# A change to a kernel

A Trainium2 kernel in raw Bass. Each change is traced through the code before it is run; then its result is given, and at the end why.

## The inputs

From the reference program:

~~~python
D_MODEL = 1024
BATCH = 1
SEQ = 1024
DEPTH = 1
CHUNK = 64
HEAD_DIM = 64
SWA_Q_HEADS = 8
SWA_KV_HEADS = 2
SWA_GROUP = SWA_Q_HEADS // SWA_KV_HEADS
SWA_WIDTH = SWA_Q_HEADS * HEAD_DIM
SWA_KV_WIDTH = SWA_KV_HEADS * HEAD_DIM
SWA_WINDOW = 128
SWA_WINDOW_CHUNKS = SWA_WINDOW // CHUNK
SB_HEADS = 8
SB_WIDTH = SB_HEADS * HEAD_DIM
SB_BLOCK = 128
ROPE_THETA = 10000.0
LN_EPS = 1e-5
DEEPNORM_ALPHA = (2.0 * DEPTH) ** 0.25
DEEPNORM_BETA = (8.0 * DEPTH) ** -0.25
COL_SIZES = (SWA_WIDTH, SWA_KV_WIDTH, SWA_KV_WIDTH, SWA_WIDTH,
             SB_WIDTH, SB_WIDTH, SB_WIDTH, SB_WIDTH,
             D_MODEL, D_MODEL)
IN_WIDTH = sum(COL_SIZES)
kernel_name = "hybrid_swa_sink_stickbreaking_gated_deepnorm"
_drawn_inputs = setup_inputs
def setup_inputs(seed: int = 0) -> dict:
    key = jax.random.key(seed)
    ks = jax.random.split(key, 9)
    f32 = jnp.float32
    x = jax.random.normal(ks[0], (BATCH, SEQ, D_MODEL), f32)
    w_in = jax.random.normal(ks[1], (DEPTH, D_MODEL, IN_WIDTH), f32) * D_MODEL ** -0.5
    b_in = 0.02 * jax.random.normal(ks[2], (DEPTH, IN_WIDTH), f32)
    sinks = 0.5 * jax.random.normal(ks[3], (DEPTH, SWA_Q_HEADS), f32)
    w_up_a = jax.random.normal(ks[4], (DEPTH, SWA_WIDTH, D_MODEL), f32) * (SWA_WIDTH ** -0.5) * DEEPNORM_BETA
    w_up_b = jax.random.normal(ks[5], (DEPTH, SB_WIDTH, D_MODEL), f32) * (SB_WIDTH ** -0.5) * DEEPNORM_BETA
    w_out = jax.random.normal(ks[6], (DEPTH, D_MODEL, D_MODEL), f32) * (D_MODEL ** -0.5) * DEEPNORM_BETA
    ln_g = 1.0 + 0.02 * jax.random.normal(ks[7], (DEPTH, D_MODEL), f32)
    ln_b = 0.02 * jax.random.normal(ks[8], (DEPTH, D_MODEL), f32)
    return {"x": x, "w_in": w_in, "b_in": b_in, "sinks": sinks, "w_up_a": w_up_a,
            "w_up_b": w_up_b, "w_out": w_out, "ln_g": ln_g, "ln_b": ln_b}
def setup_inputs(seed=0):
    import zlib
    import numpy as np
    out = dict(_drawn_inputs(seed))
    spreads = {}
    factors = {'b_in': 8.0, 'sinks': 8.0, 'w_up_a': 4.056, 'ln_g': 2.862, 'ln_b': 2.991}
    for name, (base, spread) in spreads.items():
        noise = np.random.default_rng([zlib.crc32(name.encode()), seed]).standard_normal(out[name].shape)
        drawn = base * np.exp(spread * noise) if base else spread * noise
        out[name] = __import__('jax').numpy.asarray(drawn.astype(out[name].dtype))
    for name, factor in factors.items():
        out[name] = (out[name] * factor).astype(out[name].dtype)
    return out
~~~

## The kernel

This version passes the check below. Parts that the changes do not touch are left out, as marked.

~~~python
from contextlib import ExitStack
import numpy as np
import concourse.bass as bass
from concourse import mybir
F32 = mybir.dt.float32
F32R = mybir.dt.float32r
ACT = mybir.ActivationFunctionType
ALU = mybir.AluOpType
AX_X = mybir.AxisListType.X
P = 128
SEQ = 1024
D = 1024
HD = 64
KT = D // P
SB = SEQ // P
HALF = 512
CHUNK = 64
NCHUNK = SEQ // CHUNK
GROUP = 4
PAIRS = 4
# ... lines 21 to 31 left out
PER_PAIR = 5
STEPS = PER_PAIR * PAIRS
ORDER = (1, 2, 6, 5, 7, 3, 4)
NP = len(ORDER)
# ... lines 36 to 39 left out
STEP_END = STEP_0 + 2 * NP * PAIRS
LAST_PAIR = NP * (N_PAIRS - 1)
UP_PAIRS = KT // 2
ALL_PAIRS = N_PAIRS + UP_PAIRS
ALL_PRODUCTS = NP * ALL_PAIRS
LAST_UP = NP * (ALL_PAIRS - 1)
# ... lines 46 to 52 left out
GATE_SLOT = {(0, 0): 0, (1, 0): 1, (0, 1): 2, (1, 1): 3}
# ... lines 54 to 76 left out
    return sum(len(parts(i)) for i in range(s))
# ... lines 78 to 80 left out
        for _, at, n in parts(s):
# ... lines 82 to 87 left out
    return sum(len(weight_pieces(i)) for i in range(s)) + sum(h < half for h, _, _ in weight_pieces(s))
# ... lines 89 to 91 left out
    at = STEP_0 + 2 * NP * (s // PER_PAIR) + 3 * (s % PER_PAIR)
# ... lines 93 to 106 left out
def ring_order():
    order = []
    for s in range(STEPS + 2):
# ... lines 110 to 113 left out
        if s < STEPS and s % PER_PAIR == 1:
# ... lines 115 to 117 left out
RING_AT = {key: i for i, key in enumerate(RING)}
def ring_count(i, outputs):
    return sum((kind == "o") == outputs for kind, _, _ in RING[:i])
OUT_ORDER = (tuple((n, i) for n in (1, 2, 6) for i in range(GROUP))
             + ((5, 0), (5, 1), (3, 0), (5, 2), (3, 1), (5, 3), (3, 2), (3, 3))
             + ((7, 0), (7, 1), (4, 0), (7, 2), (4, 1), (7, 3), (4, 2), (4, 3)))
OUT_PARTS = {1: ("A11", "B11"), 2: ("A12", "B21"), 6: ("s2", "t2"), 5: ("s1", "t1"), 3: ("s4", "B22"),
             7: ("s3", "t3"), 4: ("A22", "t4")}
# ... lines 126 to 140 stand in the diff
    return OUT_ORDER.index((n, i)) + 1
def mma3(pe, out, w_hi, w_lo, x_hi, x_lo, first, last, goes_on=False):
    pe.matmul(out, w_hi, x_hi, start=first, stop=False, skip_group_check=goes_on)
    pe.matmul(out, w_hi, x_lo, start=False, stop=False, skip_group_check=goes_on)
    return pe.matmul(out, w_lo, x_hi, start=False, stop=last, skip_group_check=goes_on)
def build(nc, xt, xn, w, bias, cos, sin, sinks, ln_g, ln_b, out):
    with ExitStack() as ctx:
        def sb(name, shape, dt=F32, where=ctx):
            return where.enter_context(nc.sbuf_tensor(name, shape, dt))
        def sem(name):
            return ctx.enter_context(nc.semaphore(name))
        def halves(t):
            return t.rearrange("p (a b) -> p a b", a=2)
# ... lines 154 to 160 stand in the diff
            wo_r = sb("wo_r", [P, 2, D], F32, raw_low)
        x_hi = sb("x_hi", [P, KT, SEQ], F32R)
        x_lo = sb("x_lo", [P, KT, SEQ], F32R)
        t_ops = sb("t_ops", [P, 3, 2, 4, HALF], F32R)
# ... lines 165 to 167 left out
        w_x = sb("w_x", [P, HALF])
        v_t = sb("v_t", [P, SEQ])
        o_b0 = sb("o_b0", [P, SEQ])
        tmp = sb("tmp", [P, 2, HALF])
# ... lines 172 to 211 left out
        def sig_g(p):
            return halves(qs[(p + 1) % 2])
        w_t = [k[:].rearrange("p h t -> p (h t)").rearrange("p (k h t) -> p k h t", h=2, t=P) for k in keep]
        with ExitStack() as u:
            o_t = sb("o_t", [P, KT, SEQ], F32, u)
            raw_c = sb("raw_c", [P, D], F32, u)
            sig_m = sb("sig_m", [P, 8, HALF], F32, u)
            raw_d = sb("raw_d", [P, D], F32, u)
        rows = (raw[:, 0, :], raw[:, 1, :], raw_c[:], raw_d[:])
        g_bc = sig_m[:, 4:6, :].rearrange("p a b -> p (a b)")
        b_bc = sig_m[:, 6:8, :].rearrange("p a b -> p (a b)")
        sig_d = nc.dram_tensor("sig_d", (KT, 2, P, SEQ), F32, kind="Internal").ap()
        up_sum_d = {n: nc.dram_tensor(f"up_sum{n}_d", (P, UP_PAIRS, HALF), F32, kind="Internal").ap()
# ... lines 225 to 230 stand in the diff
        z_both = ps[:, 2:6, :].rearrange("p (h a) b -> p h (a b)", h=2)
        def quarter(t, kh, nh):
            return t[:, 4 * kh:4 * kh + 4, half(nh)]
        op_hi = [quarter(x_hi, kh, nh) for kh, nh in ((0, 0), (1, 0), (1, 1), (0, 1))]
        op_lo = [quarter(x_lo, kh, nh) for kh, nh in ((0, 0), (1, 0), (1, 1), (0, 1))]
# ... lines 236 to 253 left out
        def up_sum(t, ab):
            if t < 3:
                return halves(((v_t, o_b0), (raw_c, raw_d))[t - 1][ab])
# ... lines 257 to 263 left out
            return t[OPERAND[ORDER[pos]]][:, 2 * ab:2 * ab + 2, :]
        def out_tile(name):
            slot = OUT_SLOT[name]
# ... lines 267 to 282 stand in the diff
        def out_bank(i, second):
            return ps[:, i if second else 4 + i, :]
        def made_row(s, h):
            if s < GROUP:
                return rows[s][:, half(h)]
            return sig_m[:, s - GROUP, :] if h else o_t[:, s, half(0)]
# ... lines 289 to 312 left out
        def block_at(sp, m, nh):
            if sp in Q_PAIRS:
                return qa[sp][:, 8 * nh:8 * nh + 8, m, :]
            if sp in G_PAIRS:
                slot = GATE_SLOT[m, nh]
# ... lines 318 to 329 left out
        x_in = [sem(f"x_in{k}") for k in range(2 * KT)]
        raw_in = [sem(f"raw_in{i}") for i in range(2)]
        wo_in = [sem(f"wo_in{i}") for i in range(KT // 2)]
# ... lines 333 to 351 left out
        t_lo = {t: sem(f"t_lo{t}") for t in range(1, 5)}
        half_set = (t_hi[3], 2)
        def counted(late, n):
            return late[0], late[1] + n
        part_hi, part_lo, w_sum, product_done = sem("part_hi"), sem("part_lo"), sem("w_sum"), sem("product_done")
# ... lines 357 to 362 left out
        z_done, keep_set, beta_set = sem("z_done"), sem("keep_set"), sem("beta_set")
        kq_hi, kq_lo = sem("kq_hi"), sem("kq_lo")
        keep_cut, beta_cut, scanned, w_ready = sem("keep_cut"), sem("beta_cut"), sem("scanned"), sem("w_ready")
        turned, turned_out, o_done, o_set = sem("turned"), sem("turned_out"), sem("o_done"), sem("o_set")
# ... lines 367 to 369 left out
        o_back, gate_in, ga_sig, ga_mul, ga_set = (
            [sem(f"o_back{k}") for k in range(KT)], sem("gate_in"), sem("ga_sig"), sem("ga_mul"), sem("ga_set"))
        oh_done, ol_done = sem("oh_done"), sem("ol_done")
        u_raw = {t: sem(f"u_raw{t}") for t in range(1, 5)}
        up_mul, m_set = sem("up_mul"), sem("m_set")
# ... lines 375 to 380 stand in the diff
            sem("r_set"), sem("ln_chain"), sem("ln_var"), sem("ln_std"),
            sem("ln_nb"), sem("ln_norm"), sem("ln_out"))
        ln_gain, ln_last = sem("ln_gain"), sem("ln_last")
        block = ctx.enter_context(nc.Block())
        def wait_block(eng, i, m, nh):
            if (m, nh) == (1, 0):
                eng.wait_ge(bank_read, NP * i + 7)
            else:
                eng.wait_ge(block_sum, 3 * i + BLOCKS.index((m, nh)) + 1)
        def rope_at(i, b):
            return ROPE_ORDER.index((i, b))
        twos = NCHUNK // 2
        @block.sync
        def _(sp):
# ... lines 395 to 403 left out
            def load_up(q):
# ... lines 405 to 413 left out
                if which in up_sum_d:
                    src = up_sum_d[which][:, j, :]
                else:
                    src = w[UP_0 + 2 * j + (which == 4)][:, half(which != 1)]
                sp.dma_start(up_raw(q), src).then_inc(up_in[n % UP_RAWS], 16)
            def swap_halves(i, b):
                m, nh = BLOCKS[b]
                wait_block(sp, i, m, nh)
                if i == Q_PAIRS[0] and b == 0:
                    sp.wait_ge(t_lo[2], 2)
                    sp.wait_ge(t_lo[4], 2)
# ... lines 425 to 435 left out
            def window_store(j):
                sp.wait_ge(oa_free, j + 1)
                sp.dma_start(o_d[0:GROUP][:, :, P * j:P * (j + 1)].rearrange("a p t -> p a t"),
                             oa_st[:, j % 2]).then_inc(oa_out[j % 2], 16)
            def merge_gate_store(i, m, nh):
# ... lines 441 to 443 left out
                else:
                    sp.wait_ge(block_sig, 3 * (i - MG_PAIR) + BLOCKS.index((m, nh)) + 1)
                sp.dma_start(sig_d[i - MG_PAIR, m][:, half(nh)], block_at(i, m, nh)).then_inc(sig_out[at], 16)
            def output_back(k):
                if k == 0:
                    sp.wait_ge(o_done, STEPS)
                    sp.wait_ge(o_set, SB * PAIRS)
# ... lines 451 to 457 stand in the diff
                        sp.wait_ge(gate_out[slot], 16 * len(G_PAIRS))
                    for nh in range(2):
                        sp.wait_ge(sig_out[4 + nh], 16)
                else:
                    sp.wait_ge(ga_set, a)
# ... lines 463 to 476 stand in the diff
                    sp.wait_ge(block_sum, up_block_sums(j, 1))
                elif j > 0:
                    sp.wait_ge(up_mul, 4 * (j - 1) + b + 1)
                if j == 0:
                    for i in {0: (0, 1, 2, 3), 1: (), 2: (4, 5), 3: (6, 7)}[b]:
                        sp.wait_ge(sig_out[i], 16 * KT // 2)
                sp.dma_start(up_gate(b), sig_d[2 * j + m][:, :, half(nh)].rearrange("a p t -> p a t")).then_inc(sig_in[b], 16)
            def after(q):
                i, pos = q // NP, q % NP
                if i >= N_PAIRS:
                    j = i - N_PAIRS
                    if pos == 0:
                        if j == 0:
                            up_gates(j, 0)
                        up_gates(j, 1)
                    if pos == (2 if j == 0 else 3):
                        up_gates(j, 3)
                    if pos == 4 and j + 1 < UP_PAIRS:
                        up_gates(j + 1, 0)
                    if pos == 5:
                        up_gates(j, 2)
                if pos < 2 and i + 1 < N_PAIRS:
                    load_a1(i + 1, pos)
                if pos == 2 and i + 1 < N_PAIRS:
                    load_a2(i + 1)
                for n in up_raw_loads(q):
                    load_up(n)
                if i in Q_PAIRS and pos in (2, 4, 5, 6):
                    swap_halves(i, (2, 4, 5, 6).index(pos))
                if i in G_PAIRS and pos in (2, 6):
                    for b in {2: (0,), 6: (1, 2, 3)}[pos]:
                        gate_store(i, *BLOCKS[b])
                if MG_PAIR <= i < N_PAIRS and pos in (3, 6):
                    for b in {3: (0,), 6: (1, 2, 3)}[pos]:
                        merge_gate_store(i, *BLOCKS[b])
            for h in range(2):
                for k in range(KT):
# ... lines 514 to 521 left out
                    sp.dma_start(xr[:, k, half(h)], xt[k][:, half(h)]).then_inc(x_in[KT * h + k], 16)
                if h == 0:
                    for dst, src in ((bias_c, bias), (sink_c, sinks)):
                        sp.dma_start(dst[:], src).then_inc(const_in, 16)
# ... lines 526 to 540 left out
            for s in range(STEPS):
                for q in made(s):
                    after(q)
# ... lines 544 to 547 left out
            for q in range(STEP_END, ALL_PRODUCTS):
                after(q)
                if q == STEP_END + 2:
                    gate_back(0)
                if q == STEP_END + 4:
                    sp.wait_ge(o_set, SB * PAIRS)
                    sp.dma_start(o_d[KT - 1], o_b[1][:]).then_inc(ob_out, 16)
# ... lines 555 to 560 stand in the diff
                    load_out("B11")
                elif q == LAST_UP + 3:
                    load_out("B21")
                elif q == LAST_UP + 5:
                    load_out("t2")
                    sp.wait_ge(part_lo, ALL_PRODUCTS)
                    for s in range(2):
                        sp.dma_start(rows[s], xn[s]).then_inc(xn_in[0], 16)
            load_out("t1")
            sp.wait_ge(m_set, 4 * UP_PAIRS)
            for s in range(2, GROUP):
# ... lines 572 to 574 left out
            sp.dma_start(sig_m[:, 0:GROUP, :], xn[GROUP:SB][:, :, half(1)].rearrange("a p t -> p a t")).then_inc(xn_in[0], 16)
# ... lines 576 to 579 left out
            sp.wait_ge(wo_lo, out_ready("s4"))
            sp.wait_ge(xn_in[1], 32)
            sp.dma_start(o_t[:, GROUP:SB, half(0)], xn[GROUP:SB][:, :, half(0)].rearrange("a p t -> p a t")).then_inc(xn_in[1], 16)
            def store_rows(s):
                for h in range(2):
                    sp.wait_ge(ln_out, 2 * s + h + 1)
                    sp.dma_start(out[s][:, half(h)], o_t[:, s % 4, half(h)]).then_inc(out_done[s % 4][0], 16)
            def store_last():
                for h in range(2):
                    sp.wait_ge(ln_last, h + 1)
                    sp.dma_start(out[SB - 1][:, half(h)], o_t[:, (SB - 1) % 4, half(h)]).then_inc(out_done[(SB - 1) % 4][0], 16)
# ... lines 591 to 593 left out
            for s in range(4):
                sp.wait_ge(*counted(out_done[s], 32 * (SB // 4)))
# ... lines 596 to 669 left out
        def _(act):
# ... lines 671 to 835 left out
            def window_group(i):
# ... lines 837 to 840 left out
                src = ps[:, 6 + i % 2, :]
# ... lines 842 to 857 left out
            def after(q):
                read_bank(q)
                split_next(q)
# ... lines 861 to 966 left out
            def turned_values(p):
# ... lines 968 to 972 left out
                for g in range(2):
                    at = RING_AT["v", p, g]
                    act.wait_ge(turned, ring_count(at, False) + 1)
                    act.activation(v_n[:, 4 * g:4 * g + 4, :].rearrange("p a d -> p (a d)"),
                                   ps[:, 6 + at % 2, :], ACT.Copy).then_inc(turned_out, 1)
            def keeps(s):
                w = P * key_blocks(s)
                act.wait_ge(z_done, s + 1)
                if s >= 2:
                    act.wait_ge(o_done, s - 1)
# ... lines 983 to 991 left out
            for s in range(STEPS):
# ... lines 993 to 1007 left out
                after(made_here[1])
                if last_of_pair:
                    queries_hi(s // PER_PAIR + 1, OTHER_TILES)
                if s % PER_PAIR == 0:
                    gate_b_sigmoid(s // PER_PAIR)
                if s % PER_PAIR == 1:
# ... lines 1014 to 1026 stand in the diff
                else:
# ... lines 1028 to 1033 stand in the diff
                    act.wait_ge(wo_done, out_made(6, GROUP - 1))
                act.activation(out_tile(name)[0][:, at, :], out_source(name)[:, at, :], ACT.Copy).then_inc(wo_hi, 1)
            def copy_first(i):
                act.wait_ge(bank_read, ALL_PRODUCTS)
                act.wait_ge(wo_done, out_made(1, i))
                act.activation(out_bank(i, True), out_bank(i, False), ACT.Copy).then_inc(p1_copied[0], 1)
            def both_hi(name):
# ... lines 1041 to 1048 stand in the diff
            out_hi("A12", 1)
# ... lines 1050 to 1068 stand in the diff
                act.activation(st[:, 2:3], st[:, 1:2], ACT.Sqrt, bias=eps_c[:, 0:1]).then_inc(ln_std, 1)
                if s == SB - 1:
                    break
                act.wait_ge(ln_nb, s + 1)
# ... lines 1073 to 1076 left out
        def _(dve):
            def first_weights_lo(n, i):
# ... lines 1079 to 1083 left out
                dve.tensor_tensor(w_lo[:, n, at], raw[:, n, at], w_hi[:, n, at].bitcast(F32),
                                  ALU.subtract).then_inc(first_lo if i < 2 else lo_done, 1)
            def sum_raw(t):
                for i in range(2):
                    o = x_raw(*SUM_AT[t], i)
                    if t == 1:
                        dve.wait_ge(x_lo_done, 2 * KT)
                        dve.tensor_tensor(o, x_raw(0, 1, i), o, ALU.subtract).then_inc(t_raw[t], 1)
                    elif t == 3:
                        dve.wait_ge(t_raw[1], i + 1)
                        dve.tensor_tensor(o, x_raw(1, 1, i), o, ALU.subtract).then_inc(t_raw[t], 1)
                    elif t == 2:
                        dve.wait_ge(t_raw[3], i + 1)
                        dve.tensor_tensor(o, o, x_raw(0, 0, i), ALU.subtract).then_inc(t_raw[t], 1)
                    else:
                        dve.wait_ge(t_raw[2], i + 1)
                        dve.tensor_tensor(o, o, x_raw(1, 1, i), ALU.subtract).then_inc(t_raw[t], 1)
# ... lines 1101 to 1139 left out
            def weight_sums(i, first):
                a11, a12, a21, a22 = (raw[:, m, half(kh)] for m in range(2) for kh in range(2))
                if first:
                    dve.wait_ge(a2_in, 16 * (i + 1))
                    dve.wait_ge(part_lo, NP * i + 1)
                    dve.tensor_tensor(a11, a11, a21, ALU.subtract).then_inc(w_sum, 1)
                    dve.wait_ge(w_sum, 4 * i + 1)
                    dve.tensor_tensor(w_x[:], a22, a11, ALU.subtract).then_inc(w_sum, 1)
                else:
                    dve.wait_ge(w_sum, 4 * i + 2)
                    dve.tensor_tensor(a21, a21, a22, ALU.add).then_inc(w_sum, 1)
                    dve.wait_ge(part_lo, NP * i + 2)
                    dve.tensor_tensor(a12, a12, w_x[:], ALU.subtract).then_inc(w_sum, 1)
            def low_part(q):
                dve.wait_ge(part_hi, q + 1)
                dve.tensor_tensor(ring_slot(w_lo, q), part_of(q), ring_slot(w_hi, q).bitcast(F32),
                                  ALU.subtract).then_inc(part_lo, 1)
            def gate_b_product(p):
                for h in range(2):
                    o = o_b[p % 2][:, half(h)]
                    dve.wait_ge(gate_sig, 2 * p + h + 1)
                    dve.tensor_tensor(o, o, sig_g(p)[:, h, :], ALU.mult).then_inc(gate_set, 1)
            def gate_a_product(a):
                dve.wait_ge(ga_sig, a + 1)
                dve.tensor_tensor(v_t[:], v_t[:], o_b0[:], ALU.mult).then_inc(ga_mul, 1)
                dve.wait_ge(o_back[a], 16)
                dve.wait_ge(ga_mul, a + 1)
                dve.tensor_tensor(o_t[:, a, :], o_t[:, a, :], v_t[:], ALU.mult).then_inc(ga_set, 1)
            def up_sums(t, ab):
# ... lines 1169 to 1171 left out
                if t == 1:
                    if ab == 0:
                        dve.wait_ge(ga_set, GROUP)
                    else:
                        for k in range(GROUP, KT):
                            dve.wait_ge(o_back[k], 16)
                    dve.tensor_tensor(o, quarter_of(0, 0), quarter_of(0, 1), ALU.subtract).then_inc(u_raw[t], 1)
# ... lines 1179 to 1184 stand in the diff
                    dve.wait_ge(u_raw[1], ab + 1)
                    dve.tensor_tensor(o, quarter_of(1, 1), o, ALU.subtract).then_inc(u_raw[t], 1)
                else:
                    dve.wait_ge(u_raw[2], ab + 1)
                    dve.wait_ge(ol_done, 2 + ab + 1)
                    dve.scalar_tensor_tensor(out=o, in0=up_sum(2, ab), scalar=-1.0, in1=o, op0=ALU.mult,
                                             op1=ALU.subtract).then_inc(u_raw[t], 1)
            def branch_lo(pos, ab):
                dve.wait_ge(oh_done, 2 * pos + ab + 1)
                dve.tensor_tensor(up_operand(op_lo, pos, ab), up_source(pos, ab),
                                  up_operand(op_hi, pos, ab).bitcast(F32), ALU.subtract).then_inc(ol_done, 1)
            def merge(j, b):
# ... lines 1197 to 1199 left out
                if b == 0 and j > 0:
                    dve.wait_ge(product_done, NP * (N_PAIRS + j) + 2)
# ... lines 1202 to 1205 left out
                dve.tensor_tensor(o, up_seeded(j) if b == 0 and j > 0 else o, up_gate(b), ALU.mult).then_inc(up_mul, 1)
                dve.wait_ge(up_mul, e + 1)
                dve.wait_ge(ol_done, 10 if j == 0 else 2 * NP)
                dve.tensor_tensor(o_t[:, 2 * j + m, half(nh)], o[:, 0, :], o[:, 1, :], ALU.add).then_inc(m_set, 1)
            def after(q):
                sums(q)
                for n in next_parts(q):
                    low_part(n)
                rotations(q)
                if q - 1 in GATE_A_AT:
                    gate_a_product(GATE_A_AT.index(q - 1))
                merges(q)
                for ab in range(2):
                    if q in UP_SPLITS:
                        branch_lo(UP_SPLITS[q], ab)
                    if (q, ab) == (LAST_PAIR + 4, 0):
                        add_block(N_PAIRS - 1, 2)
                    if q in UP_SUMS:
                        up_sums(UP_SUMS[q], ab)
# ... lines 1225 to 1343 left out
            def gated_out(s):
# ... lines 1345 to 1348 left out
                for i, (t, _, _) in enumerate(parts(s)):
                    o = o_b[p % 2][:, P * t:P * (t + 1)]
                    dve.tensor_tensor(o, o, ps[:, 6 + RING_AT["o", s, 0] % 2, P * i:P * (i + 1)],
                                      ALU.mult).then_inc(o_set, 1)
# ... lines 1353 to 1358 left out
            for s in range(STEPS):
# ... lines 1360 to 1373 left out
                after(made_here[1])
# ... lines 1375 to 1380 left out
                for q in made_here[2:]:
                    after(q)
            gated_out(STEPS - 2)
# ... lines 1384 to 1399 stand in the diff
                out_lo(name, 0)
                out_lo(name, 1)
            def out_sum(name, p):
# ... lines 1403 to 1422 stand in the diff
                dve.wait_ge(wo_done, out_made(2, i))
                dve.scalar_tensor_tensor(out=r, in0=r, scalar=ALPHA, in1=out_bank(i, True), op0=ALU.mult,
                                         op1=ALU.add).then_inc(c11_set[0], 1)
            def c12_first(i):
                r = made_row(i, 1)
                dve.wait_ge(wo_done, out_made(6, i))
                dve.scalar_tensor_tensor(out=r, in0=r, scalar=ALPHA, in1=out_bank(i, False), op0=ALU.mult,
                                         op1=ALU.subtract).then_inc(u1_read[0], 1)
            def c12_last(i):
                r = made_row(i, 1)
                dve.wait_ge(*counted(u1_read, i + 1))
                dve.wait_ge(wo_done, out_made(3, i))
                dve.tensor_tensor(r, r, out_bank(i, True), ALU.add).then_inc(r_set, 1)
            def c22_first(i):
                r = made_row(GROUP + i, 1)
                dve.wait_ge(xn_in[0], 48)
                dve.wait_ge(wo_done, out_made(5, i))
                dve.scalar_tensor_tensor(out=r, in0=r, scalar=ALPHA, in1=out_bank(i, True), op0=ALU.mult,
                                         op1=ALU.add).then_inc(p5_read[0], 1)
            def c22_last(i):
                r = made_row(GROUP + i, 1)
                dve.wait_ge(*counted(p5_read, i + 1))
                dve.wait_ge(wo_done, out_made(7, i))
                dve.tensor_tensor(r, r, out_bank(i, False), ALU.subtract).then_inc(u2_read[0], 1)
            def c21(i):
                r = made_row(GROUP + i, 0)
                dve.wait_ge(xn_in[1], 48)
                dve.wait_ge(wo_done, out_made(4, i))
                dve.scalar_tensor_tensor(out=r, in0=r, scalar=ALPHA, in1=out_bank(i, False), op0=ALU.mult,
                                         op1=ALU.add).then_inc(r_set, 1)
            chain = 0
            def statistics(s, h):
                nonlocal chain
                if s < GROUP:
                    if h:
                        dve.wait_ge(r_set, s + 1)
                    else:
                        dve.wait_ge(*counted(c11_set, s + 1))
                elif h:
                    dve.wait_ge(*counted(u2_read, s - GROUP + 1))
# ... lines 1463 to 1478 left out
            def scale_of(s):
# ... lines 1480 to 1485 left out
                dve.scalar_tensor_tensor(out=st[:, 4:5], in0=st[:, 0:1], scalar=-1.0, in1=st[:, 3:4],
                                         op0=ALU.mult, op1=ALU.mult).then_inc(ln_nb, 1)
            def row_done(i):
                c12_last(i)
# ... lines 1490 to 1543 stand in the diff
            scale_of(3)
            statistics(4, 1)
            c22_last(1)
            statistics(5, 1)
# ... lines 1548 to 1568 left out
            dve.wait_ge(*counted(out_done[s % 4], 32))
            dve.wait_ge(ln_var, SB)
            for h in range(2):
                dve.scalar_tensor_tensor(out=y[:, half(h)], in0=made_row(s, h), scalar=st[:, 0:1],
                                         in1=g_bc[:, half(h)], op0=ALU.subtract,
                                         op1=ALU.mult).then_inc(ln_chain, 1)
# ... lines 1575 to 1583 left out
        def _(pe):
# ... lines 1585 to 1761 left out
            def values(s):
# ... lines 1763 to 1772 left out
                last.then_inc(o_done, 1)
# ... lines 1774 to 1793 left out
            values(STEPS - 2)
            product(STEP_END)
            turn(STEPS - 1, (0, 1))
            product(STEP_END + 1)
            values(STEPS - 1)
            for q in range(STEP_END + 2, ALL_PRODUCTS):
                product(q)
            def out_product(n, i):
                s_name, t_name = OUT_PARTS[n]
# ... lines 1803 to 1811 stand in the diff
                    pe.wait_ge(*counted(c11_set, i + 1))
                elif n == 3:
                    pe.wait_ge(*counted(p5_read, i + 1))
                elif n == 7:
                    pe.wait_ge(*counted(u1_read, i + 1))
                elif n == 4:
                    pe.wait_ge(*counted(u2_read, i + 1))
# ... lines 1819 to 1826 stand in the diff
            for n, i in OUT_ORDER:
                out_product(n, i)
def columns():
    at = np.cumsum([0, 512, 128, 128, 512, 512, 512, 512, 512, D, D])
    q_a, k_a, v_a, gate_a, q_b, k_b, v_b, gate_b, mg_a, mg_b = at[:-1]
    tile = np.arange(P)
    def heads(base, i):
        return np.concatenate([base + HD * (GROUP * g + i) + np.arange(HD) for g in range(2)])
    order = {K_A: k_a + tile, V_A: v_a + tile}
    for i in range(GROUP):
# ... lines 1837 to 1883 left out
~~~

## The check

Each version is built for the chip and then run in the instruction-level simulator with its race detector on. The run must end, and the outputs must be finite and agree with the reference within bounds. A version can fail by a data race, a semaphore race, a deadlock, NaN or inf, wrong values, a read of memory that it has not written, or a refusal by the build. The simulator fills memory that was never written with NaN and refuses most reads of bytes that still belong to an earlier tile. The race detector takes semaphore waits and drains, with what follows from them, as order. Queue order serves between TensorE's matmuls and transposes, except in the row-tile case below; on another engine it does not order a compute instruction's write after an earlier compute instruction's read, whatever the distance. It also counts as data races, when nothing orders them, two engines on one PSUM bank and 32-partition quadrant, reads included; two matmuls from different row tiles of one tiling mode into one bank and quadrant; and two Pool instructions in which different Q7 cores both read or both write the same 16 partitions, the cores being counted from each operand's start partition. A wait on an engine's compute instruction covers its earlier compute instructions. Most reads of SBUF or PSUM bytes last written under another tensor's name are refused, padding included.

## Change 1, to the kernel above

~~~diff
--- before.py
+++ after.py
@@ -126,15 +126,25 @@
 RING_SLOT = 7
 OUT_SLOT = {"A11": 1, "B11": 0, "B21": 5, "A12": 4, "s2": 2, "t2": 6, "s1": RING_SLOT, "t1": 3, "s4": 4, "B22": 5,
             "s3": 1, "t3": 0, "t4": 6, "A22": 2}
-SPLIT_ORDER = tuple(OUT_SLOT)
-OUT_SUMS = ("s1", "s2", "s4", "s3")
-OUT_LOADS = {"B11": 1, "B21": 1, "t2": 1, "t1": 1, "B22": 2, "t3": 2, "t4": 2}
+OUT_SUMS = ("s3", "s2", "s4", "s1")
+OUT_LOADS = {"B11": 0, "B21": 1, "t2": 2, "t1": 2, "B22": 2, "t3": 1, "t4": 3}
+STAGED = (("t2", 0), ("t2", 1), ("t1", 0), ("t1", 1))
+STAGED_NAMES = ("t2", "t1")
+STAGE_LOADS = {STEP_END + 1: 0, STEP_END + 3: 1, STEP_END + 5: 2, STEP_END + 7: 3}
+STAGE_SPLITS = {STEP_END + 4: 0, STEP_END + 7: 1, STEP_END + 10: 2, STEP_END + 12: 3}
 def out_pieces(name):
     return (slice(0, 2), slice(2, 3), slice(3, 4)) if name == "A12" else (slice(0, 2), slice(2, 4))
-def out_split(name, p):
-    return sum(len(out_pieces(n)) for n in SPLIT_ORDER[:SPLIT_ORDER.index(name)]) + p + 1
+def pieces_of(*names):
+    return tuple((n, p) for n in names for p in range(len(out_pieces(n))))
+HIGH_ORDER = pieces_of("A11", "B11", "B21", "A12", "s2", "t2", "s1", "s3", "t1", "s4", "t3", "B22", "A22", "t4")
+LOW_ORDER = (pieces_of("A11", "B11") + (("B21", 0), ("A12", 0), ("A12", 1), ("B21", 1), ("A12", 2))
+             + pieces_of("s2", "s1", "s3", "s4", "B22", "t3", "A22", "t4"))
+def highs(name, p):
+    return HIGH_ORDER.index((name, p)) + 1
+def lows(name, p):
+    return LOW_ORDER.index((name, p)) + 1
 def out_ready(name):
-    return out_split(name, len(out_pieces(name)) - 1)
+    return lows(name, len(out_pieces(name)) - 1)
 def out_summed(name, p):
     return 2 * OUT_SUMS.index(name) + p + 1
 def out_made(n, i):
@@ -154,7 +164,7 @@
         def half(h):
             return slice(HALF * h, HALF * (h + 1))
         with ExitStack() as raw_low:
-            sb("below_x", [P, KT, SEQ], F32, raw_low)
+            wo_h = sb("wo_h", [P, KT, SEQ], F32, raw_low)
             wo_x = sb("wo_x", [P, KT, SEQ], F32, raw_low)
             wo_t = sb("wo_t", [P, 3, 2, 4, HALF], F32, raw_low)
             sb("below_r", [P, 2, D], F32, raw_low)
@@ -225,6 +235,8 @@
                     for n in (5, 6, 7, 3)}
         out_sum_d = {n: nc.dram_tensor(f"out_sum_{n}_d", (P, GROUP, HALF), F32, kind="Internal").ap()
                      for n in ("t1", "t2", "t3", "t4")}
+        out_low_d = {n: nc.dram_tensor(f"out_low_{n}_d", (P, GROUP, HALF), F32, kind="Internal").ap()
+                     for n in STAGED_NAMES}
         gate_d = nc.dram_tensor("gate_d", (GROUP, P, SEQ), F32, kind="Internal").ap()
         o_d = nc.dram_tensor("o_d", (KT, P, SEQ), F32, kind="Internal").ap()
         ps = ctx.enter_context(nc.psum_tensor("ps", [P, 8, HALF], F32))
@@ -267,16 +279,18 @@
             if slot < RING_SLOT:
                 return op_hi[slot], op_lo[slot]
             return (w_hi[:].rearrange("p a (b c) -> p (a b) c", b=2), w_lo[:].rearrange("p a (b c) -> p (a b) c", b=2))
-        def out_room(name):
+        def out_room(name, low=True):
             slot = OUT_SLOT[name]
             if slot < 4:
-                return quarter(wo_x, *((0, 0), (1, 0), (1, 1), (0, 1))[slot])
+                return quarter(wo_x if low else wo_h, *((0, 0), (1, 0), (1, 1), (0, 1))[slot])
             if slot < RING_SLOT:
-                return wo_t[:, slot - 4, 1]
+                return wo_t[:, slot - 4, 1 if low else 0]
             return wo_r[:].rearrange("p a (b c) -> p (a b) c", b=2)
+        def stage_raw(u):
+            return halves(raw_c[:]) if u == 0 else halves(o_t[:, 3 + u, :])
         def out_source(name):
-            at = {"A11": (0, 0), "A12": (1, 0), "A22": (1, 1), "s4": (1, 0)}.get(name)
-            return quarter(o_t, *at) if at else out_room(name)
+            at = {"A11": (0, 0), "A12": (1, 0), "A22": (1, 1), "s4": (1, 0), "s3": (0, 1)}.get(name)
+            return quarter(o_t, *at) if at else out_room(name, name not in STAGED_NAMES)
         out_tiles = w[W_OUT:W_OUT + KT].rearrange("(g k) p c -> g p k c", g=2)
         def out_quarter(kh, fh):
             return out_tiles[kh][:, :, half(fh)]
@@ -375,6 +389,9 @@
         wo_hi, wo_lo, wo_done = sem("wo_hi"), sem("wo_lo"), sem("wo_done")
         c11_set, u1_read, p5_read, u2_read = ((t_raw[t], 2) for t in range(1, 5))
         out_done = ((sem("out_done0"), 0), (sem("out_done1"), 0), (t_hi[4], 2), (t_lo[4], 2))
+        stage_in, stage_out = ([(x_in[4 * e + u], 16) for u in range(len(STAGED))] for e in range(2))
+        b11_in = [(x_in[KT + p], 16) for p in range(2)]
+        stage_hi, stage_lo = ((t_lo[t], 2) for t in (1, 2))
         p1_copied, s_set = ((t_hi[t], 2) for t in (1, 2))
         wo_summed = (sem("wo_summed"), 0)
         r_set, ln_chain, ln_var, ln_std, ln_nb, ln_norm, ln_out = (
@@ -451,7 +468,23 @@
                     for i in range(2):
                         sp.wait_ge(oa_out[i], 16 * NCHUNK // 4)
                     sp.wait_ge(ob_out, 16 * PAIRS)
+                for u in range(1, len(STAGED)):
+                    if k == 3 + u:
+                        sp.wait_ge(*counted(stage_out[u], 16))
                 sp.dma_start(o_t[:, k, :], o_d[k]).then_inc(o_back[k], 16)
+            def stage_load(u):
+                name, p = STAGED[u]
+                if u == 0:
+                    sp.wait_ge(z_done, STEPS)
+                    sp.wait_ge(kq_lo, 3 * PAIRS)
+                    sp.wait_ge(*counted(wo_summed, 16 * 8))
+                else:
+                    sp.wait_ge(o_done, STEPS)
+                sp.dma_start(stage_raw(u), out_sum_d[name][:, out_pieces(name)[p], :]).then_inc(stage_in[u][0], 16)
+            def stage_store(u):
+                name, p = STAGED[u]
+                sp.wait_ge(*counted(stage_lo, u + 1))
+                sp.dma_start(out_low_d[name][:, out_pieces(name)[p], :], stage_raw(u)).then_inc(stage_out[u][0], 16)
             def gate_back(a):
                 if a == 0:
                     for slot in GATE_SLOT.values():
@@ -463,14 +496,25 @@
                 sp.dma_start(v_t[:], gate_d[a]).then_inc(gate_in, 16)
             def load_out(name):
                 slot, n = OUT_SLOT[name], OUT_LOADS[name]
-                if n == 1:
-                    sp.wait_ge(product_done, LAST_UP + {0: 0, 5: 2, 6: 4, 3: 6}[slot] + 1)
-                else:
+                if slot == 0 and n == 0:
+                    sp.wait_ge(product_done, LAST_UP + 1)
+                    for p, at in enumerate(out_pieces(name)):
+                        sp.dma_start(out_room(name)[:, at, :], out_quarter(0, 0)[:, at, :]).then_inc(b11_in[p][0], 16)
+                    return
+                if name in ("t3", "B22", "t4"):
                     sp.wait_ge(wo_done, out_made({"t3": 1, "B22": 2, "t4": 6}[name], GROUP - 1))
-                if name == "t2":
-                    sp.wait_ge(*counted(wo_summed, 16 * 8))
+                else:
+                    sp.wait_ge(product_done, LAST_UP + {5: 2, 6: 4, 3: 6}[slot] + 1)
                 src = out_sum_d[name] if name in out_sum_d else out_quarter(int(name[1]) - 1, int(name[2]) - 1)
-                sp.dma_start(out_room(name), src).then_inc(wo_in[(0, 5, 6, 3).index(slot)], 16)
+                landed = wo_in[(0, 5, 6, 3).index(slot)]
+                if name in STAGED_NAMES:
+                    for u in range(len(STAGED)):
+                        if STAGED[u][0] == name:
+                            sp.wait_ge(*counted(stage_out[u], 16))
+                    sp.dma_start(out_room(name, False), src).then_inc(landed, 16)
+                    sp.dma_start(out_room(name), out_low_d[name]).then_inc(landed, 16)
+                else:
+                    sp.dma_start(out_room(name), src).then_inc(landed, 16)
             def up_gates(j, b):
                 m, nh = UP_BLOCKS[b]
                 if b == 2:
@@ -555,6 +599,10 @@
                 for a in range(1, GROUP):
                     if q == GATE_A_AT[a - 1] + 2:
                         gate_back(a)
+                if q - 1 in STAGE_SPLITS:
+                    stage_store(STAGE_SPLITS[q - 1])
+                if q in STAGE_LOADS:
+                    stage_load(STAGE_LOADS[q])
                 if q in OUTPUTS_BACK:
                     output_back(OUTPUTS_BACK.index(q))
                 if q == LAST_UP + 1:
@@ -1014,13 +1062,22 @@
                     turned_values(s // PER_PAIR)
                 for q in made_here[2:]:
                     after(q)
+            def stage_high(u):
+                act.wait_ge(*counted(stage_in[u], 16))
+                if u > 0:
+                    act.wait_ge(*counted(stage_lo, u))
+                act.activation(halves(raw_d[:].bitcast(F32R)), stage_raw(u), ACT.Copy).then_inc(stage_hi[0], 1)
             after(STEP_END)
             turned_blocks(STEPS - 1, (0, 1))
-            for q in range(STEP_END + 1, ALL_PRODUCTS - 3):
+            for q in range(STEP_END + 1, ALL_PRODUCTS - 4):
                 after(q)
+                if q in STAGE_SPLITS:
+                    stage_high(STAGE_SPLITS[q])
             def out_hi(name, p):
                 slot, at = OUT_SLOT[name], out_pieces(name)[p]
-                if name in OUT_LOADS:
+                if name == "B11":
+                    act.wait_ge(*counted(b11_in[p], 16))
+                elif name in OUT_LOADS:
                     act.wait_ge(wo_in[(0, 5, 6, 3).index(slot)], 16 * OUT_LOADS[name])
                 elif name in OUT_SUMS:
                     act.wait_ge(*counted(s_set, out_summed(name, p)))
@@ -1028,6 +1085,8 @@
                     act.wait_ge(m_set, {"A11": 8, "A12": (12, 13, 16)[p], "A22": 16}[name])
                 if name in ("A11", "A12"):
                     act.wait_ge(product_done, LAST_UP + (2 if name == "A11" else 4))
+                elif name == "s3":
+                    act.wait_ge(wo_done, out_made(1, GROUP - 1))
                 elif name == "s4":
                     act.wait_ge(wo_done, out_made(2, GROUP - 1))
                 elif name == "A22":
@@ -1041,8 +1100,9 @@
                 out_hi(name, 0)
                 out_hi(name, 1)
             both_hi("A11")
+            after(ALL_PRODUCTS - 4)
+            both_hi("B11")
             after(ALL_PRODUCTS - 3)
-            both_hi("B11")
             after(ALL_PRODUCTS - 2)
             both_hi("B21")
             out_hi("A12", 0)
@@ -1050,19 +1110,19 @@
             after(ALL_PRODUCTS - 1)
             copy_first(0)
             copy_first(1)
+            copy_first(2)
             out_hi("A12", 2)
-            copy_first(2)
             copy_first(3)
             both_hi("s2")
             both_hi("t2")
             both_hi("s1")
+            both_hi("s3")
             both_hi("t1")
             both_hi("s4")
+            both_hi("t3")
             both_hi("B22")
-            both_hi("s3")
-            both_hi("t3")
+            both_hi("A22")
             both_hi("t4")
-            both_hi("A22")
             for s in range(SB):
                 act.wait_ge(ln_var, s + 1)
                 st = small[:, s % 2, :]
@@ -1179,6 +1239,8 @@
                 elif t == 2:
                     dve.wait_ge(u_raw[1], ab + 1)
                     dve.wait_ge(z_done, STEPS)
+                    dve.wait_ge(*counted(stage_out[0], 16))
+                    dve.wait_ge(*counted(stage_lo, len(STAGED)))
                     dve.scalar_tensor_tensor(out=o, in0=up_sum(1, ab), scalar=-1.0, in1=quarter_of(1, 1), op0=ALU.mult,
                                              op1=ALU.subtract).then_inc(u_raw[t], 1)
                 elif t == 3:
@@ -1384,16 +1446,20 @@
             after(STEP_END)
             after(STEP_END + 1)
             gated_out(STEPS - 1)
-            for q in range(STEP_END + 2, ALL_PRODUCTS - 3):
+            def stage_low(u):
+                dve.wait_ge(*counted(stage_hi, u + 1))
+                dve.tensor_tensor(stage_raw(u).bitcast(F32R), stage_raw(u), halves(raw_d[:]),
+                                  ALU.subtract).then_inc(stage_lo[0], 1)
+            for q in range(STEP_END + 2, LAST_UP + 2):
                 after(q)
+                if q in STAGE_SPLITS:
+                    stage_low(STAGE_SPLITS[q])
             def out_lo(name, p):
                 at = out_pieces(name)[p]
                 hi, lo = out_tile(name)
-                dve.wait_ge(wo_hi, out_split(name, p))
+                dve.wait_ge(wo_hi, highs(name, p))
                 if name == "s2":
-                    dve.wait_ge(*counted(s_set, out_summed("s4", p)))
-                elif name == "s1":
-                    dve.wait_ge(*counted(s_set, out_summed("s2", p)))
+                    dve.wait_ge(*counted(s_set, out_summed("s1", p)))
                 dve.tensor_tensor(lo[:, at, :], out_source(name)[:, at, :], hi[:, at, :].bitcast(F32),
                                   ALU.subtract).then_inc(wo_lo, 1)
             def both_lo(name):
@@ -1403,20 +1469,23 @@
                 at = out_pieces(name)[p]
                 a11, a12, a21, a22 = (quarter(o_t, kh, nh)[:, at, :] for nh in range(2) for kh in range(2))
                 o = out_source(name)[:, at, :]
-                if name == "s1":
+                if name == "s3":
+                    dve.wait_ge(m_set, 8)
+                    dve.tensor_tensor(o, a11, a21, ALU.subtract).then_inc(s_set[0], 1)
+                elif name == "s2":
+                    dve.wait_ge(*counted(s_set, out_summed("s3", p)))
                     dve.wait_ge(m_set, (12, 15)[p])
-                    dve.wait_ge(product_done, ALL_PRODUCTS)
-                    dve.tensor_tensor(o, a21, a22, ALU.subtract).then_inc(s_set[0], 1)
-                elif name == "s2":
-                    dve.wait_ge(*counted(s_set, out_summed("s1", p)))
-                    dve.tensor_tensor(o, out_room("s1")[:, at, :], a11, ALU.subtract).then_inc(s_set[0], 1)
+                    dve.wait_ge(product_done, LAST_UP + 6)
+                    dve.scalar_tensor_tensor(out=o, in0=a21, scalar=-1.0, in1=a22, op0=ALU.mult,
+                                             op1=ALU.subtract).then_inc(s_set[0], 1)
                 elif name == "s4":
                     dve.wait_ge(*counted(s_set, out_summed("s2", p)))
                     dve.wait_ge(wo_lo, out_ready("A12"))
                     dve.tensor_tensor(o, a12, out_room("s2")[:, at, :], ALU.add).then_inc(s_set[0], 1)
                 else:
-                    dve.wait_ge(wo_done, out_made(1, GROUP - 1))
-                    dve.tensor_tensor(o, a11, a21, ALU.subtract).then_inc(s_set[0], 1)
+                    dve.wait_ge(product_done, ALL_PRODUCTS)
+                    dve.wait_ge(*counted(s_set, out_summed("s2", p)))
+                    dve.tensor_tensor(o, out_room("s2")[:, at, :], a11, ALU.add).then_inc(s_set[0], 1)
             def c11(i):
                 r = made_row(i, 0)
                 dve.wait_ge(xn_in[i // 2], 32)
@@ -1490,54 +1559,58 @@
                 statistics(i, 0)
                 statistics(i, 1)
                 variance(i)
+            def both_sums(name):
+                out_sum(name, 0)
+                out_sum(name, 1)
+            both_sums("s3")
+            after(ALL_PRODUCTS - 5)
             both_lo("A11")
+            after(ALL_PRODUCTS - 4)
+            out_lo("B11", 0)
             after(ALL_PRODUCTS - 3)
-            both_lo("B11")
+            out_lo("B11", 1)
             after(ALL_PRODUCTS - 2)
-            both_lo("B21")
+            out_lo("B21", 0)
             out_lo("A12", 0)
-            out_lo("A12", 1)
             after(ALL_PRODUCTS - 1)
             merge(UP_PAIRS - 1, 2)
             merge(UP_PAIRS - 1, 3)
+            out_lo("A12", 1)
+            out_lo("B21", 1)
             out_lo("A12", 2)
-            for name in ("s1", "s2", "s4"):
-                out_sum(name, 0)
-                out_sum(name, 1)
+            for name in ("s2", "s4", "s1"):
+                both_sums(name)
             both_lo("s2")
-            both_lo("t2")
-            both_lo("s1")
             c11(0)
-            out_lo("t1", 0)
+            out_lo("s1", 0)
             c11(1)
-            out_lo("t1", 1)
+            out_lo("s1", 1)
             c11(2)
+            out_lo("s3", 0)
             c12_first(0)
+            out_lo("s3", 1)
             c11(3)
             both_lo("s4")
             c12_first(1)
+            c12_first(2)
             both_lo("B22")
-            c12_first(2)
             c12_first(3)
-            out_sum("s3", 0)
-            out_sum("s3", 1)
             c22_first(0)
-            both_lo("s3")
+            out_lo("t3", 0)
             c22_first(1)
-            out_lo("t3", 0)
+            out_lo("t3", 1)
             dve.wait_ge(ln_in, 32)
             row_done(0)
-            out_lo("t3", 1)
+            out_lo("A22", 0)
             scale_of(0)
             c22_first(2)
+            out_lo("A22", 1)
+            row_done(1)
             out_lo("t4", 0)
-            row_done(1)
-            out_lo("t4", 1)
             scale_of(1)
             c22_first(3)
-            out_lo("A22", 0)
+            out_lo("t4", 1)
             row_done(2)
-            out_lo("A22", 1)
             scale_of(2)
             row_done(3)
             c22_last(0)
@@ -1803,9 +1876,6 @@
                 (s_h, s_l), (t_h, t_l) = out_tile(s_name), out_tile(t_name)
                 if n == 2:
                     pe.wait_ge(*counted(p1_copied, i + 1))
-                    pe.wait_ge(wo_lo, out_ready("B21"))
-                else:
-                    pe.wait_ge(wo_lo, max(out_ready(s_name), out_ready(t_name)))
                 if n == 1:
                     pe.wait_ge(up_mul, 4 * (UP_PAIRS - 2 + i // 2) + 1)
                 elif n == 5:
@@ -1819,8 +1889,14 @@
                 goes_on = n not in (1, 5)
                 tokens = slice(P * i, P * (i + 1))
                 for k in range(4):
-                    if n == 2 and i == 0 and k != 1:
-                        pe.wait_ge(wo_lo, out_split("A12", max(k - 1, 0)))
+                    if i == 0:
+                        for name in (s_name, t_name):
+                            for p, at in enumerate(out_pieces(name)):
+                                if at.start == k:
+                                    if name in STAGED_NAMES:
+                                        pe.wait_ge(wo_hi, highs(name, p))
+                                    else:
+                                        pe.wait_ge(wo_lo, lows(name, p))
                     last = mma3(pe, out_bank(i, n in (2, 5, 3)), s_h[:, k, tokens], s_l[:, k, tokens], t_h[:, k, :],
                                 t_l[:, k, :], k == 0 and not goes_on, k == 3, goes_on)
                 last.then_inc(wo_done, 1)
~~~

### Trace

1. Hunks in order.
 - Tables: `OUT_LOADS`, `OUT_SUMS`, `STAGED`, and separate `HIGH_ORDER` and `LOW_ORDER` counts for `wo_hi` and `wo_lo`.
 - `below_x` becomes `wo_h`, F32 [128, 8, 1024], same size.
 - New DRAM `out_low_d` for t2 and t1.
 - `out_room(name, low)`, `stage_raw`, and s3 moved into o_t quarter (0,1).
 - `x_in` and `t_lo` reused as stage semaphores.
 - SP: `stage_load`, `stage_store`, `output_back` waits, `load_out` rewritten, calls placed in the product loop.
 - ACT: `stage_high`, new order of highs, a wait for s3.
 - DVE: waits in `up_sums`, `stage_low`, new sums and new order of lows.
 - PE: waits per piece at i == 0.

2. Table counts. Each name has two pieces except A12 with three. `HIGH_ORDER` runs A11 1-2, B11 3-4, B21 5-6, A12 7-9, s2 10-11, t2 12-13, s1 14-15, s3 16-17, t1 18-19, s4 20-21, t3 22-23, B22 24-25, A22 26-27, t4 28-29. ACT issues A11, B11, B21, A12 0, A12 1, A12 2, s2, t2, s1, s3, t1, s4, t3, B22, A22, t4: it matches (the copies between increment another semaphore).
 `LOW_ORDER` runs A11, B11, B21 0, A12 0, A12 1, B21 1, A12 2, s2, s1, s3, s4, B22, t3, A22, t4. The DVE calls are in that order. t2 and t1 have no low entry and no `out_lo` call.

3. Reused semaphores. `x_in[k]` gets one 16 in the first load. `stage_in[u]` is `x_in[0..3]`, `stage_out[u]` is `x_in[4..7]`, `b11_in` is `x_in[8..9]`; each starts at 16 and rises to 32 once. `t_lo[1]` and `t_lo[2]` start at 2 and serve highs and lows, four each; `out_done` uses `t_lo[4]`, so nothing collides.

4. Staging hand-over. For u = 0 SP loads `raw_c`, ACT waits 32 and writes `raw_d` through a bitcast of the same tensor, DVE waits `stage_hi` 1 and rewrites `raw_c` with the remainder, SP waits `stage_lo` 1 and stores. For u = 1 ACT waits `stage_lo` 1 before it overwrites `raw_d`. For u = 3 it waits 3. Rows o_t 4, 5, 6 hold u = 1, 2, 3, and `output_back` waits the store for k = 4, 5, 6. The reuse of raw_d and o_t closes. Whether `up_sums(2)` falls behind `stage_low(3)` on the DVE rests on `UP_SUMS`, which is left out.

5. Load counts. Slot 6 takes t2 high and t2 low, 16 each, so 32 matches `OUT_LOADS["t2"]` = 2; t4 then gives 48, matching 3. Slot 3: t1 twice, 32. Slot 5: B21 16, B22 32. Slot 0: B11 uses `b11_in`, t3 16. No partial count can satisfy ACT's wait, since 32 requires both DMAs in full; the Trainium skill's DMA page says that only the full increment means landed data.

6. Sums. s3 = a11 - a21, written over a21. s2 = -(s3) - a22 = a21 - a11 - a22, as the old s2 (a21 - a22 - a11). s4 = a12 + s2. s1 = s2 + a11 = a21 - a22, as before. `m_set` 8 covers tiles 0 to 3, all that s3 needs. ACT overwrites x_lo? No: s3's high goes to slot 1 of x_hi after `wo_done` of product 1, and its low waits that high. The values hold.

7. PE waits. For i = 0, n = 1: k = 0 waits A11 0 and B11 0, k = 2 waits piece 1. For A12, k = 0, 2, 3. For i > 0, program order keeps the waits. For staged names PE waits `wo_hi, highs(name, p)`, e.g. 12 for t2 piece 0; ACT had waited `wo_in` 32, so the low DMA is ordered too. Ordering closes.

8. Who writes the bytes of t_l, under which name? For t1, slot 3, `out_tile` gives `op_lo[3]` = `quarter(x_lo, 0, 1)`. In the old code `out_lo` read `out_room` under `wo_x` and wrote `lo` under `x_lo`, so PE read its own name. Now `sp.dma_start(out_room(name), out_low_d[name])` writes `quarter(wo_x, 0, 1)`, the aliasing F32 tensor allocated in `raw_low`, and nothing writes `x_lo` there afterwards, since t1 has no `out_lo`.
 Does another instruction re-own the bytes? ACT's `out_hi("t1")` reads `wo_h` and writes `x_hi`, re-owning only the high. The low remains last written by `wo_x`.

9. The same for t2, slot 6: the DMA writes `wo_t[:, 2, 1]`, while PE takes `op_lo[6]` from `out_tile`; that list's tail is left out, but the printed `t_ops` aliases `wo_t`. PE's matmul for n = 6 reads `t_l[:, 0, :]`, k = 0, i = 0, after `wo_hi` 12. Every schedule has the DMA landed by then. The check refuses most reads of bytes last written under another tensor's name. For t1 in product 5 the printed lines settle it fully.

10. High side compare: raw t1 and t2 arrive under `wo_h` and `wo_t`, are read under those names, and are rewritten as x_hi and t_ops by ACT. That half respects the naming; only the low misses the step.

11. Weighing. Counts, sums and semaphore reuse come out right. The certain fault is the matmul read of staged lows whose last writer is the alias tensor; it is met on every schedule in product 6, or at the latest in product 5. Possible but unseen is the position of `up_sums(2)`. The forecast is a refused read of memory belonging to another tensor.

Verdict before the run: it reads memory that it has not written, or goes out of bounds (chance of passing: 12 in 100).

### Result

The version read memory that it had not written, or went out of bounds.

~~~text
RuntimeError: Attempt to read data for sbuf tensor t_ops (id: 13) accessed memory that's potentially conflicting with
  - wo_t (line 159, 
~~~

## Trying a fix

Steps 8 and 9 found it: the message names `t_ops` as read and `wo_t`, line 159, as the conflict, t2's low in slot 6; its rest is cut. t1 has the same slip under `wo_x`. A rounding copy into `out_tile(name)[1]` must precede `wo_hi`, covering both.

~~~diff
--- before.py
+++ after.py
@@ -1092,4 +1092,6 @@
                 elif name == "A22":
                     act.wait_ge(wo_done, out_made(6, GROUP - 1))
+                if name in STAGED_NAMES:
+                    act.activation(out_tile(name)[1][:, at, :], out_room(name)[:, at, :], ACT.Copy)
                 act.activation(out_tile(name)[0][:, at, :], out_source(name)[:, at, :], ACT.Copy).then_inc(wo_hi, 1)
             def copy_first(i):
~~~

ACT has waited for both DMAs, 32 on `wo_in`, before it rewrites each low piece in place under the operand's name as F32R. The high that follows carries the `wo_hi` increment for which the PE waits, so it covers the copy and no count moves. The staged subtraction already gave F32R values, so the copy should keep them. The risk is a second fault in product 5 or later, in parts the run had not reached. Chance of passing: 80 in 100.

The patched version passed the check.

The run confirms that a write under the operand's name clears the refusal for t2 and t1; it was not run on a chip. The four copies put equal values onto bytes already right, so they only quiet the ownership check, and they bring back one compute instruction for each staged low piece. "A rounding copy ... must precede" is too strong: `stage_low` had already rounded, and the destination in `load_out` is another place to mend.

## Why change 1 failed

The check's rule on names decides the case: most reads of bytes last written under another tensor's name are refused, this matmul's among them. Before the change `out_lo` protected these lines. It read the room and wrote `lo[:, at, :]` from `out_tile`, so it subtracted and also passed the bytes to the matmul operand's name. If both names cover the same addresses, as the old in-place use implies, a chip would read the same bytes: only the checker objects. No chip run shows this.

The trace in hindsight. The forecast was right. Step 8 decided it, by asking under whose name the low bytes of t1 stand once its `out_lo` is gone; step 9 carried it to t2, met first because product 6 precedes product 5. Step 9 leaned on the left-out tail of the operand lists for slot 6, and the message bears the pair out. Step 4 left the position of `up_sums(2)` open because `UP_SUMS` is not printed; the patched version keeps that code and passes, so the check found no deadlock or race there.

To carry over. When a change alters which instruction last writes bytes that two tensor names share, check that the last write before each read carries the name that the read uses. Here a DMA through the staging alias took the place of the subtraction into the operand; correct waits and addresses alone do not satisfy this checker.
